# A change to a kernel

A Trainium2 kernel in raw Bass. Each change is traced through the code before it is run; then its result is given, and at the end why.

## The inputs

From the reference program:

~~~python
D_MODEL = 1024
BATCH = 1
SEQ = 512
DEPTH = 1
HEAD_DIM = 64
N_MIXERS = 4
GROUP_WIDTH = D_MODEL // N_MIXERS
N_GROUP_HEADS = GROUP_WIDTH // HEAD_DIM
BLOCK = 128
RMS_EPS = 1e-6
SWA_WINDOW = 128
SWA_KV_HEADS = N_GROUP_HEADS // 2
POOL_WINDOWS = (2, 4, 8, 16)
POOL_GROUP_CH = GROUP_WIDTH // len(POOL_WINDOWS)
CMP_LEN = 32
CMP_STRIDE = 16
SEL_BLOCK = 64
NSA_TOP_N = 16
NSA_WINDOW = 512
NSA_FORCE = 1e4
DN_CONV = 4
DN_CHUNK = 64
N_EXPERT_GROUPS = 4
EXPERTS_PER_GROUP = 4
EXPERT_TOP_K = 2
D_EXPERT = D_MODEL // 2
IN_SIZES = (GROUP_WIDTH, SWA_KV_HEADS * HEAD_DIM, SWA_KV_HEADS * HEAD_DIM,
            GROUP_WIDTH,
            GROUP_WIDTH, 6 * HEAD_DIM, 3 * N_GROUP_HEADS,
            3 * GROUP_WIDTH, GROUP_WIDTH, N_GROUP_HEADS, N_GROUP_HEADS)
IN_WIDTH = sum(IN_SIZES)
IN_OFFSETS = tuple(int(o) for o in np.cumsum(IN_SIZES)[:-1])
kernel_name = 'hybrid_parallel_heads_hier_moe'
F32 = jnp.float32
~~~

## The kernel

This version passes the check below. Parts that the changes do not touch are left out, as marked.

~~~python
import itertools
from contextlib import ExitStack
import concourse.bass as bass
from concourse import mybir
F32 = mybir.dt.float32
BF16 = mybir.dt.bfloat16
I32 = mybir.dt.int32
U32 = mybir.dt.uint32
ALU = mybir.AluOpType
ACT = mybir.ActivationFunctionType
AX = mybir.AxisListType
P = 128
D = 1024
KT = D // P
S = 512
ST = S // P
HD = 64
# ... lines 18 to 32 left out
NCMP = (S - CMP_LEN) // CMP_STRIDE + 1
CH = 64
NCH = S // CH
G, EG = 4, 4
E = G * EG
F = 512
FT = F // P
# ... lines 40 to 53 stand in the diff
ZBA = 256 + 8
class Link:
    def __init__(self, eng, done):
        self.eng, self.done, self.n = eng, done, 0
    def __call__(self, ins):
        self.n += 1
        ins.then_inc(self.done, 1)
        self.eng.wait_ge(self.done, self.n)
def sbuf_map(nc):
    base = 16512
    tensors = {}
    def at(name, off, shape, dt=F32):
        n = 4 if dt in (F32, I32, U32) else 2
        for x in shape[1:]:
            n *= x
        assert base + off + n <= 229368, (name, off, n)
        tensors[name] = nc.alloc_sbuf_tensor_at(name, shape, dt, offset=base + off)
        return off + (n + 31) // 32 * 32
    K = 1024
# ... lines 73 to 129 left out
    at("x2T", RN + 8 * K, [P, KT, P])
    at("fnb", RN + 12 * K, [P, D])
    at("g1b", RN + 12 * K, [P, D])
    RH = RN + 16 * K
    at("sq", RH + 16 * K, [P, 2, ST, GW])
    at("hT", RH, [P, KT, S])
    at("yT", RH, [P, KT, S])
    o = at("hidm", RH, [P, F])
    o = at("hidT", o, [P, FT, P])
    o = at("yo", o, [P, D])
    o = at("sg", o, [P, F])
    o = at("g2s", o, [P, 512])
    o = at("g2m", o, [P, D])
# ... lines 143 to 150 stand in the diff
                     ("M1", [P, ST, E]), ("M2", [P, ST, E]), ("chosen", [P, ST + 1, E]), ("earlier", [P, ST + 1, E]), ("rank", [P, ST, E]),
                     ("count", [P, E]), ("xe", [P, E]), ("t16", [P, E]), ("incl", [P, E]), ("bb", [P, E]),
                     ("w1t", [P, ST]), ("w2t", [P, ST]), ("slotf", [P, 2, ST]), ("rf", [P, 1 + EXTRA + E]),
                     ("key", [P, E]), ("versus", [P, E, E]), ("size", [P, E]), ("pad", [P, E]), ("tile0", [P, E])):
        o2 = at(n, o2, shape)
# ... lines 156 to 161 stand in the diff
    o2 = at("route_i", o2, [P, 1 + EXTRA + E], I32)
    o2 = at("list", o2, [P, E + EXTRA], U32)
    o2 = at("g2q", o2, [P, 256])
    assert o2 <= RH + 16 * K + 20 * K + 8 * K
    for n, w in (("aqT", 2), ("akT", 1), ("plT", 2), ("cqT", 2), ("kcvT", 1), ("kselT", 1), ("kwinT", 1)):
        o = at(n, o, [P, w, S])
# ... lines 168 to 212 left out
def build(nc, A, out):
    ctx = ExitStack()
    T = sbuf_map(nc)
# ... lines 216 to 245 left out
    rden = stat("rden", 4)
    esk = stat("esk", 4)
    nmc, dnc, rdc = (stat(n, 2, ST, 2) for n in ("nmc", "dnc", "rdc"))
    one = stat("one", 1)
    rmod = stat("rmod", 2, KT)
    rshift, rA = rmod[:, 0], rmod[:, 1]
    PS = [ctx.enter_context(nc.psum_tensor(f"ps{i}", [P, 512], F32)) for i in range(8)]
    sems = {}
    dve_link, pool_link = [None], [None]
    def sem(name):
        if name not in sems:
            sems[name] = ctx.enter_context(nc.semaphore(name))
        return sems[name]
# ... lines 259 to 265 left out
    idf, idb, cols = T["idf"], T["idb"], T["cols"]
# ... lines 267 to 295 left out
        at = POINTS.index(point)
# ... lines 297 to 306 left out
        at = POINTS.index(point)
# ... lines 308 to 324 left out
    def bank_empty(eng, n):
        who, k = out_count[n]
        eng.wait_ge(sem("proj_out_" + who), k)
    def all_out(eng, n):
        for who in ("act", "dve"):
            k = max([c for w, c in out_count[:n + 1] if w == who])
            eng.wait_ge(sem("proj_out_" + who), k)
    def empty_item(eng, scalar, n):
# ... lines 333 to 337 left out
        if name == "cin":
            if j >= 2:
                eng.wait_ge(sem("conv_done"), j - 1)
# ... lines 341 to 427 left out
        link = dve_link[0]
# ... lines 429 to 465 left out
        link = dve_link[0]
# ... lines 467 to 482 left out
        link = dve_link[0]
# ... lines 484 to 504 left out
    def act_cmp_evict(act):
        act.wait_ge(sem("compressed_pe"), COMPRESSED["cmp_tr"])
        nc.scalar.activation(T["pTc"][:], PROBS[0][:, :], ACT.Copy).then_inc(sem("compressed_act"), 1)
# ... lines 508 to 586 left out
        link = dve_link[0]
# ... lines 588 to 592 left out
        link = dve_link[0]
# ... lines 594 to 631 left out
    def act_attention_step(act, s):
# ... lines 633 to 650 left out
        if TR_LAG <= s < NPS + TR_LAG:
# ... lines 652 to 656 left out
            for b in range(2):
                act.wait_ge(sem("prob_tr"), 2 * w + b + 1)
                nb = nk // P
                a.activation(T["pTr"][:, w % 2, b, 0:nb, :].rearrange("p j c -> p (j c)"), PROBS[b][:, 0:nk],
                             ACT.Copy).then_inc(sem("pT_out"), 1)
# ... lines 662 to 688 left out
    def act_dn_norm(act):
        act.wait_ge(sem("var"), 3)
        nc.scalar.activation(rso, sso, ACT.Sqrt).then_inc(sem("sd"), 1)
# ... lines 692 to 702 left out
    def pool_windows(pool, n):
        g = nc.gpsimd
        link = pool_link[0]
# ... lines 706 to 712 left out
        for p0, p1, c in (((0, P, 0), (0, P, 1)), ((HD, P, 0), (0, P, 1)), ((0, P, 1),), ((HD, P, 1),))[n]:
            g.tensor_copy(dst[p0:p1, c, 0:s], src[p0:p1, c, 0:s])
            link(g.tensor_tensor(dst[p0:p1, c, s:S], src[p0:p1, c, s:S], src[p0:p1, c, 0:S - s], ALU.add))
        p0, p1, c = HD * (n % 2), HD * (n % 2) + HD, n // 2
        pool.wait_ge(sem("cnt"), 1)
        link(g.tensor_scalar(d[p0:p1, c, w:S], dst[p0:p1, c, w:S], 1.0 / w, 0.0, ALU.mult, ALU.add))
        link(g.tensor_tensor(d[p0:p1, c, 0:w], dst[p0:p1, c, 0:w], poolrec[p0:p1, 0:w], ALU.mult))
        g.tensor_tensor(d[p0:p1, c, :], d[p0:p1, c, :], x[p0:p1, c, :], ALU.subtract).then_inc(sem("pool_d"), 1)
        pool.wait_ge(sem("pool_d"), n + 1)
    xn2_d = nc.dram_tensor("xn2_rows", [S, D], F32).ap()
    mod_d = nc.dram_tensor("mod_rows", [2, D], F32).ap()
    yo_d = nc.dram_tensor("expert_rows", [ROWS, D], F32).ap()
# ... lines 725 to 744 stand in the diff
            q.dma_start(gu[b][:, n], v[e]).then_inc(sem(f"gu_in{b}"), 16)
    def load_down(q, e, b):
        q.dma_start(dn[b][:], wd_v[e]).then_inc(sem(f"dn_in{b}"), 16)
    def sync_moe(sp):
# ... lines 749 to 754 left out
        sp.wait_ge(sem("compressed_dve"), COMPRESSED["kc_out"])
        sp.wait_ge(sem("pool_mm"), 2)
        for w, view in enumerate(first_v):
# ... lines 758 to 764 stand in the diff
            sp.dma_start(mod_d[w].rearrange("(k p) -> p k", p=P), c, allow_slow_non_contiguous=True
                         ).then_inc(sem("mod_moved"), 16)
        for i in range(ST):
            if i == 3:
                sp.wait_ge(sem("oproj_mm"), ST)
                for b in range(2):
                    load_down(sp, b, b)
            sp.wait_ge(sem("x2"), i + 1)
# ... lines 773 to 784 left out
        sp.wait_ge(sem("routing"), ROUTING["experts"])
        expert = {}
        for n in range(NBUF, E + 1):
            if n < E:
                at_rank = 1 + EXTRA + ORDER[n]
                expert[n] = sp.value_load(T["route_i"][0:1, at_rank:at_rank + 1], min_val=0, max_val=E - 1)
                if n == NBUF:
                    for part in range(4):
                        if part < 3:
                            sp.wait_ge(sem("first_gu_mm"), part + 1)
                        else:
                            sp.wait_ge(sem("gu_mm"), 1)
# ... lines 797 to 799 left out
                else:
                    if n == E - 1:
                        sp.wait_ge(sem("dn_mm"), n - NBUF)
                        load_down(sp, expert[n - 1], (n - 1) % NBUF)
                    sp.wait_ge(sem("gu_mm"), n - NBUF + 1)
                    load_gate_up(sp, expert[n], n % NBUF)
            if n > NBUF and n != E - 1:
                sp.wait_ge(sem("dn_mm"), n - NBUF)
                load_down(sp, expert[n - 1], (n - 1) % NBUF)
        sp.wait_ge(sem("gu_mm"), E - 1)
        sp.dma_start(T["fnb"][:], A["final_norm"].partition_broadcast(P)).then_inc(sem("fn_in"), 16)
        sp.wait_ge(sem("routing"), ROUTING["route_i"])
        n_extra = sp.value_load(T["route_i"][0:1, 0:1], min_val=0, max_val=EXTRA)
# ... lines 813 to 818 left out
        for i in range(ST):
            sp.wait_ge(sem("final"), i + 1)
            sp.dma_start(out[0, i * P:(i + 1) * P, :], T["x2"][:, i, :]).then_inc(sem("out_st"), 16)
        sp.wait_ge(sem("out_st"), 16 * ST)
    def pe_rows(pe, n, b, came):
# ... lines 824 to 831 left out
        ins.then_inc(sem("xg_tr"), 1)
# ... lines 833 to 838 left out
    def pe_gate_up(pe, n, b):
        w_in = gu[buffer_of(n)]
        pe.wait_ge(sem(f"gu_in{buffer_of(n)}"), 32 * loads_of(n) + (96 if n >= NBUF and not buffer_of(n) else 0))
# ... lines 842 to 859 left out
        ins.then_inc(sem("gu_mm"), 1)
# ... lines 861 to 865 left out
    def pe_down(pe, n):
# ... lines 867 to 869 left out
        pe.wait_ge(sem("yo_d"), n + 1)
        m = rows_of(n)
        if small(n):
            parts = P // m
            per = FT // parts
            d = D // parts
# ... lines 876 to 880 left out
        else:
            for f in range(FT):
                for w in range(2):
# ... lines 884 to 889 stand in the diff
            act.wait_ge(sem("xg_tr"), n + 1)
        else:
            act.wait_ge(sem("first_half"), 1)
        scale, shift = (rA, rshift) if n else (A2, mod[:, 24:32])
        m = rows_of(n)
# ... lines 895 to 898 left out
    def act_silu(act, n, b):
        act.wait_ge(sem("gu_mm"), n + 1)
        m = F * rows_of(n) // P
        nc.scalar.activation(T["sg"][:, 0:m], PS[2 * b][:, 0:m], ACT.Silu).then_inc(sem("sg"), 1)
    def act_hidden(act, n, b):
        act.wait_ge(sem("hid_tr"), n + 1)
        m = F * rows_of(n) // P
        nc.scalar.activation(T["hidT"][:].rearrange("p a b -> p (a b)")[:, 0:m], PS[2 * b][:, 0:m],
                             ACT.Copy).then_inc(sem("hidT"), 1)
    def act_output(act, n):
        act.wait_ge(sem("yo_d"), n + 2)
        start = TILE_START[ORDER[n] if n < E else n]
        m = rows_of(n)
        d = D * m // P
        for s in range(P // m):
            act.dma_start(yo_d[start:start + m, s * d:(s + 1) * d], T["yo"][m * s:m * s + m, 0:d]
                          ).then_inc(sem("yo_st"), 16)
    def dve_rows(dve, n):
# ... lines 917 to 919 left out
        dve.wait_ge(sem("xg_tr"), n + 1)
        m = rows_of(n)
# ... lines 922 to 925 left out
    def dve_product(dve, n, b):
        dve.wait_ge(sem("sg"), n + 1)
        if small(n):
            f = F * rows_of(n) // P
            ins = nc.vector.tensor_tensor(T["hidm"][:, 0:f], T["sg"][:, 0:f], PS[2 * b][:, f:2 * f], ALU.mult)
        else:
            ins = nc.vector.tensor_tensor(T["hidm"][:], T["sg"][:], PS[2 * b + 1][:, :], ALU.mult)
        ins.then_inc(sem("hidm"), 1)
# ... lines 934 to 939 stand in the diff
            g = {512: T["g2s"], 256: T["g2q"]}[d]
            ins = nc.vector.tensor_tensor(T["yo"][:, 0:d], PS[4][:, 0:d], g[:], ALU.mult)
        else:
            for w in range(2):
# ... lines 944 to 956 stand in the diff
            for n in range(2):
                ins = nc.tensor.matmul(PS[2 * (i % 2) + n][:, :], T["yT"][:, k, i * P:(i + 1) * P],
# ... lines 959 to 970 left out
    def pe_moe(pe):
# ... lines 972 to 975 left out
        for i in range(ST + 1):
            if i < ST:
                if i >= 2:
                    pe.wait_ge(sem("x2"), i - 1)
# ... lines 980 to 983 left out
                ins.then_inc(sem("oproj_mm"), 1)
# ... lines 985 to 988 left out
            if i >= 1:
                w = i - 1
                pe.wait_ge(sem("x2"), w + 1)
# ... lines 992 to 1003 left out
        pe.wait_ge(sem("routing"), ROUTING["before_tile"])
        rank = PS[4][:, 0:(ST + 1) * E]
        t.matmul(rank, T["before"][:], T["chosen"][:].rearrange("p i e -> p (i e)"), start=True, stop=False)
        t.matmul(rank, T["ones"][:], T["earlier"][:].rearrange("p i e -> p (i e)"), start=False,
                 stop=True).then_inc(sem("routing_pe"), 1)
        pe.wait_ge(sem("routing"), ROUTING["first_rows"])
# ... lines 1010 to 1015 left out
        ins.then_inc(sem("xg_tr"), 1)
        pe.wait_ge(sem("routing"), ROUTING["second_rows"])
# ... lines 1018 to 1020 left out
        ins.then_inc(sem("routing_pe"), 1)
        pe_gate_up(pe, 0, 0)
        pe.wait_ge(sem("routing"), ROUTING["places"])
        for n in range(2):
            for i in range(ST):
                ins = t.matmul(PS[5][:, 64:64 + E + EXTRA], T["in_row"][:, n, i, :], T["in_tile"][:, n, i, :],
                               start=(n + i == 0), stop=(n == 1 and i == ST - 1))
        ins.then_inc(sem("routing_pe"), 1)
        pe_rows(pe, 1, 1, 16)
        for n in range(1, E):
# ... lines 1031 to 1033 left out
                pe_down(pe, n - 1)
            pe_gate_up(pe, n, b)
            if n + 1 < E:
# ... lines 1037 to 1052 stand in the diff
            act.wait_ge(sem("x2"), i + 1)
            if i:
                act.wait_ge(sem("ss"), ST + i)
            a.activation(T["sqs"][:], T["x2"][:, i, :], ACT.Square, accum_out=ss2[:, i:i + 1]).then_inc(sem("ss"), 1)
            act.wait_ge(sem("var"), 3 + i + 1)
            a.activation(rstd2[:, i:i + 1], ss2[:, i:i + 1], ACT.Sqrt).then_inc(sem("sd"), 1)
# ... lines 1059 to 1061 left out
            for n in range(2):
                a.activation(T["x2T"][:, 4 * n:4 * n + 4, :].rearrange("p a b -> p (a b)"), PS[4 + n][:, :],
                             ACT.Copy).then_inc(sem("x2T"), 1)
        act.wait_ge(sem("oproj_mm"), ST)
        act.wait_ge(sem("ada_out"), HPS - 4)
        for name, m in (("g2m", P), ("g2s", 64), ("g2q", 32)):
            d = D * m // P
            for s in range(P // m):
                ins = a.activation(T[name][m * s:m * s + m, :], T["g2b"][m * s:m * s + m, s * d:(s + 1) * d], ACT.Copy)
        ins.then_inc(sem("g2_moved"), 1)
        act.wait_ge(sem("exp_in"), 1)
        a.activation(T["eg"][:], T["eg"][:], ACT.Exp).then_inc(sem("exp_out"), 1)
        act.wait_ge(sem("exp_in"), 2)
        a.activation(T["ed"][:], T["ed"][:], ACT.Exp).then_inc(sem("exp_out"), 1)
        act_rows(act, 0)
        act_silu(act, 0, 0)
        act_rows(act, 1)
# ... lines 1079 to 1099 stand in the diff
                act.wait_ge(sem("ss"), 2 * ST + i)
            a.activation(T["sqs"][:], T["x2"][:, i, :], ACT.Square, accum_out=ss[:, i:i + 1]).then_inc(sem("ss"), 1)
            act.wait_ge(sem("var"), 3 + ST + i + 1)
            a.activation(rstd[:, i:i + 1], ss[:, i:i + 1], ACT.Sqrt).then_inc(sem("sd"), 1)
    def dve_moe(dve):
        v = nc.vector
        link = dve_link[0]
        dve.wait_ge(sem("wr_in"), 96)
        v.tensor_tensor(T["wrA"][:], T["wr"][:], A2.unsqueeze(2).broadcast_to([P, KT, 20]),
                        ALU.mult).then_inc(sem("wrA"), 1)
        for i in range(ST):
            dve.wait_ge(sem("oproj_mm"), i + 1)
            dve.wait_ge(sem(f"xr_in{i % 2}"), 16 * (i // 2 + 1))
            for n in range(2):
                link(v.tensor_tensor(T["x2"][:, i, n * 512:(n + 1) * 512], PS[2 * (i % 2) + n][:, :],
                                     T["g1b"][:, n * 512:(n + 1) * 512], ALU.mult))
            v.tensor_tensor(T["x2"][:, i, :], T["x2"][:, i, :], T["xr"][:, i % 2], ALU.add).then_inc(sem("x2"), 1)
            c = slice(i, i + 1)
            dve.wait_ge(sem("ss"), ST + i + 1)
            v.tensor_scalar(ss2[:, c], ss2[:, c], 1.0 / D, EPS, ALU.mult, ALU.add).then_inc(sem("var"), 1)
# ... lines 1120 to 1146 left out
        v.tensor_tensor(T["eg"][:], rg, wide(mx), ALU.subtract).then_inc(sem("exp_in"), 1)
# ... lines 1148 to 1156 left out
        v.tensor_tensor(T["ed"][:], mx, m1, ALU.subtract).then_inc(sem("exp_in"), 1)
# ... lines 1158 to 1166 left out
        ins.then_inc(sem("routing"), 1)
        dve.wait_ge(sem("routing_pe"), ROUTING_PE["rank_mm"])
        rank, cnt, xe, t16, incl, bb = (T[n][:] for n in ("rank", "count", "xe", "t16", "incl", "bb"))
# ... lines 1170 to 1174 left out
            ins = v.tensor_scalar(T["in_row"][:, 0, i, :], T["row_n"][:], r16[:, i, 0:1], rstd2[:, i:i + 1],
                                  ALU.is_equal, ALU.mult)
        ins.then_inc(sem("routing"), 1)
        v.tensor_tensor(T["in_row"][:, 1], T["row_n"][:].unsqueeze(1).broadcast_to([P, ST, P]),
                        r16[:, :, 1:2].broadcast_to([P, ST, P]), ALU.is_equal).then_inc(sem("routing"), 1)
        link(v.tensor_copy(cnt, PS[4][:, ST * E:(ST + 1) * E]))
        key, versus, order, pad, tile0 = (T[n][:] for n in ("key", "versus", "size", "pad", "tile0"))
# ... lines 1182 to 1186 left out
        link(v.tensor_tensor(versus, order.unsqueeze(1).broadcast_to([P, E, E]), e1.unsqueeze(2).broadcast_to([P, E, E]),
                             ALU.is_equal))
        link(v.tensor_tensor(versus, versus, e1.unsqueeze(1).broadcast_to([P, E, E]), ALU.mult))
        link(v.tensor_reduce(T["rf"][:, 1 + EXTRA:1 + EXTRA + E], versus, AX.X, ALU.add))
        v.tensor_copy(T["route_i"][:, 1 + EXTRA:1 + EXTRA + E],
                      T["rf"][:, 1 + EXTRA:1 + EXTRA + E]).then_inc(sem("routing"), 1)
        link(v.tensor_scalar(tile0, order, float(P), None, ALU.mult))
        for m, n in enumerate(STEPS_DOWN):
            less = float(SIZES[n - 1] - SIZES[n])
            link(v.tensor_scalar(t16, order, -float(n), 0.0, ALU.add, ALU.max))
            link(v.scalar_tensor_tensor(tile0, t16, -less, tile0, ALU.mult, ALU.add))
            if m:
                link(v.tensor_scalar(t16, order, n - 0.5, less, ALU.is_gt, ALU.mult))
# ... lines 1200 to 1206 stand in the diff
        for m in (2, 3, 4):
            link(v.tensor_scalar(t16, cnt, float(m * P), None, ALU.is_gt))
            link(v.tensor_tensor(xe, xe, t16, ALU.add))
        link(v.memset(t16, 0.0))
        link(v.tensor_tensor_scan(incl, xe, t16, 0.0, ALU.add, ALU.add))
        link(v.tensor_tensor(bb, incl, xe, ALU.subtract))
        link(v.tensor_scalar(bb, bb, TILE_START[E] / P - 1.0, float(P), ALU.add, ALU.mult))
        link(v.tensor_tensor(bb, bb, tile0, ALU.subtract))
        wide_pad = pad.unsqueeze(1).broadcast_to([P, ST, E])
        link(v.tensor_tensor(e16[:], rank, wide_pad, ALU.add))
        link(v.scalar_tensor_tensor(e16[:], e16[:], float(P), wide_pad, ALU.is_ge, ALU.mult))
        link(v.tensor_tensor(rank, rank, e16[:], ALU.add))
        link(v.tensor_scalar(e16[:], rank, float(P), None, ALU.is_ge))
        link(v.scalar_tensor_tensor(r16, e16[:], -float(P), rank, ALU.mult, ALU.add))
        for m in (2, 3, 4):
            link(v.tensor_scalar(T["s16"][:], rank, float(m * P), None, ALU.is_ge))
            link(v.scalar_tensor_tensor(r16, T["s16"][:], -float(P), r16, ALU.mult, ALU.add))
        v.memset(T["yo"][:, 0:1], 0.0).then_inc(sem("yo_d"), 1)
        v.memset(T["yo"][:, 1:2], 0.0).then_inc(sem("yo_st"), 16)
        dve_rows(dve, 0)
        dve.wait_ge(sem("routing_pe"), ROUTING_PE["second_list_mm"])
        v.tensor_copy(T["list"][:, 1:2], PS[5][:, 0:1]).then_inc(sem("routing"), 1)
# ... lines 1229 to 1232 left out
            link(v.tensor_tensor(T["s16"][:], e16[:], T[m][:], ALU.mult))
            link(v.tensor_reduce(T["slotf"][:, n, :], T["s16"][:], AX.X, ALU.add))
            link(v.tensor_tensor(T["s16"][:], r16, T[m][:], ALU.mult))
            link(v.tensor_reduce(T["place"][:, n, :], T["s16"][:], AX.X, ALU.add))
        link(v.tensor_tensor(T["first"][:], T["slotf"][:], T["place"][:], ALU.subtract))
        for n in range(2):
            for i in range(ST):
                v.tensor_scalar(T["in_row"][:, n, i, :], T["row_n"][:], T["place"][:, n, i:i + 1], None, ALU.is_equal)
                ins = v.tensor_scalar(T["in_tile"][:, n, i, :], T["tile_n"][:], T["first"][:, n, i:i + 1],
                                      T["tok"][:, i:i + 1], ALU.is_equal, ALU.mult)
        ins.then_inc(sem("routing"), 1)
        dve.wait_ge(sem("routing_pe"), ROUTING_PE["list_mm"])
        v.tensor_copy(T["list"][:, 2:E + EXTRA], PS[5][:, 66:64 + E + EXTRA]).then_inc(sem("routing"), 1)
        dve_product(dve, 0, 0)
        dve_rows(dve, 1)
        w1, w2, ed = T["w1t"][:], T["w2t"][:], T["ed"][:]
        dve.wait_ge(sem("exp_out"), 1)
        link(v.tensor_reduce(w1, T["eg"][:], AX.X, ALU.add))
        dve.wait_ge(sem("exp_out"), 2)
        link(v.scalar_tensor_tensor(w1, ed, 1.0, w1, ALU.add, ALU.mult))
# ... lines 1253 to 1262 stand in the diff
            link(v.tensor_tensor(one_of, one_of, move, ALU.add))
            link(v.tensor_tensor(two, two, move, ALU.subtract))
        v.tensor_copy(T["slot"][:], T["slotf"][:]).then_inc(sem("routing"), 1)
        link(v.tensor_copy(T["rf"][:, 0:1], incl[:, E - 1:E]))
        for x in range(EXTRA):
# ... lines 1268 to 1274 stand in the diff
            dve_product(dve, n, n % 2)
# ... lines 1276 to 1299 stand in the diff
            v.tensor_scalar(ss[:, c], ss[:, c], 1.0 / D, EPS, ALU.mult, ALU.add).then_inc(sem("var"), 1)
            dve.wait_ge(sem("sd"), 3 + ST + i + 1)
            link(v.reciprocal(rstd[:, c], rstd[:, c]))
            v.scalar_tensor_tensor(x, x, rstd[:, c], T["fnb"][:], ALU.mult, ALU.mult).then_inc(sem("final"), 1)
    def pool_moe(pool):
        g = nc.gpsimd
        at = bass.IndirectOffsetOnAxis
        for b in range(2):
            pool.wait_ge(sem(f"xn2_st{b}"), 32)
        def gather(n):
            slot = ORDER[n] if n < E else n
            b = n % 2 if n < E else 0
            m = rows_of(n)
            g.indirect_dma_start(T["xg"][0:m, b, :], None, xn2_d,
                                 at(ap=T["list"][0:m, slot:slot + 1], axis=0)).then_inc(sem(f"xg_in{b}"), 16)
        for n in range(1, E):
            if n in (1, 2):
                pool.wait_ge(sem("routing"), ROUTING[("second_list", "list")[n - 1]])
            if n >= 2:
# ... lines 1319 to 1325 stand in the diff
                pool.wait_ge(sem("yo_st"), 16 * STORED[E])
            pool.wait_ge(sem("xg_tr"), n)
# ... lines 1328 to 1344 stand in the diff
            if n in (3, 4, 5):
                sp.wait_ge(sem("ada_mm"), ADA_ROWS[{3: 0, 4: 1, 5: 3}[n]])
            elif n > 5:
                sp.wait_ge(sem("ada_used"), n - 5)
            to, signal, _ = ada_slot(n)
            sp.dma_start(to, ada_v[:, :, n * 512:(n + 1) * 512]).then_inc(signal, 16)
# ... lines 1351 to 1356 left out
        for g, (a, b) in enumerate(WIN_GROUPS):
            moved = {0: "aq", OFF["ckv"]: "ckv"}.get(a)
            if moved:
                for f, to in MOVED[moved]:
                    f, to = a + HD * f, a + HD * to
                    sp.dma_start(weights(to, HD), win_v[:, :, f:f + HD]).then_inc(sem(f"win_in{g}"), 16)
# ... lines 1363 to 1367 left out
        for name, o in (("g1b", 2 * D), ("g2b", 5 * D)):
            sp.dma_start(T[name][:], A["b_ada"][0, o:o + D].partition_broadcast(P)).then_inc(sem("gb_in"), 16)
        for n in range(4, HPS):
            load_ada(n)
            if n == 5:
# ... lines 1373 to 1375 left out
                for c, name in ((slice(0, G), "w_route_group"), (slice(G, G + E), "w_route_expert")):
                    sp.dma_start(T["wr"][:, :, c],
                                 A[name][0].rearrange("(k p) e -> p k e", p=P)).then_inc(sem("wr_in"), 16)
                sp.dma_start(T["rb"][:, 0:G], A["b_route_group"][0].partition_broadcast(P)).then_inc(sem("wr_in"), 16)
# ... lines 1380 to 1385 stand in the diff
                                 T["zero"][:].unsqueeze(1).broadcast_to([P, D // P, P])).then_inc(sem("yo_zero"), 16)
        sp.wait_ge(sem("ada_used"), HPS - 4)
        w1v = A["cmp_w1"][0].rearrange("b (l d) e -> b d l e", d=HD)
        sp.dma_start(T["w1"][0:HD], w1v[0]).then_inc(sem("w1_in"), 16)
        sp.dma_start(T["w1"][HD:P], w1v[1]).then_inc(sem("w1_in"), 16)
        sp.dma_start(T["w2"][0:HD], A["cmp_w2"][0, 0]).then_inc(sem("w1_in"), 16)
        sp.dma_start(T["w2"][HD:P], A["cmp_w2"][0, 1]).then_inc(sem("w1_in"), 16)
# ... lines 1393 to 1402 left out
    def _(pool):
        link = pool_link[0] = Link(pool, sem("pool_step"))
# ... lines 1405 to 1412 left out
        g.memset(one, 1.0).then_inc(sem("ident"), 1)
# ... lines 1414 to 1435 left out
        select(T["before"][:], [[1, P]], -1, -1, 0.0)
        link(g.iota(T["cnt_i"][:], pattern=[[1, 16]], base=1, channel_multiplier=0))
        link(g.iota(T["jm_i"][:], pattern=[[1, 4]], base=-16, channel_multiplier=0))
# ... lines 1439 to 1446 stand in the diff
                link(ins)
        ins.then_inc(sem("masks"), 1)
# ... lines 1449 to 1452 left out
        link(g.tensor_scalar(T["pinned"][:], T["e1"][:], -1.0, float(E - 1), ALU.mult, ALU.add))
        for e in range(NBUF):
            link(g.memset(T["pinned"][:, e:e + 1], (NBUF - e) * 1e5))
# ... lines 1456 to 1471 left out
        def sl_decays(i):
            if i >= 1:
                pool.wait_ge(sem("dec_mm"), i)
            g.tensor_tensor(T["asl"][:], T["sl"][:].unsqueeze(1).broadcast_to([P, H, P]),
                            ga[:, i, :].unsqueeze(2).broadcast_to([P, H, P]), ALU.mult).then_inc(sem("asl"), 1)
# ... lines 1477 to 1505 left out
    def _(act):
        link = Link(act, sem("act_step"))
# ... lines 1508 to 1526 left out
        a.activation(rstd, ss, ACT.Sqrt).then_inc(sem("sd"), 1)
        for k in range(KT):
            act.wait_ge(sem("xT"), k + 1)
            a.activation(T["hT"][:, k, :], PS[k % 4][:, :], ACT.Copy).then_inc(sem("xT_out"), 1)
# ... lines 1531 to 1539 left out
        for n in range(FIRST):
            if items[n][2] == "act":
                empty_items([n])
            if n == ST:
# ... lines 1544 to 1550 left out
                a.activation(sp2, sp2, ACT.Ln, bias=one).then_inc(sem("sp_ln"), 1)
# ... lines 1552 to 1563 left out
        a.activation(rqk, sqk, ACT.Sqrt).then_inc(sem("sd"), 1)
        empty_items(items_within(0, LEAD))
        for i in range(ST):
# ... lines 1567 to 1570 left out
            a.activation(T["qdT"][:].rearrange("p a b -> p (a b)"), PS[0][0:HD, :], ACT.Copy).then_inc(sem("qT_out"), 1)
# ... lines 1572 to 1579 left out
            a.activation(T["uu"][:].rearrange("p a b -> p (a b)"), PS[4][:, :], ACT.Copy).then_inc(sem("uu0"), 1)
            act.wait_ge(sem("inT_tr"), i + 1)
            a.activation(T["inT"][:].rearrange("p a b -> p (a b)"), PS[0][:, :], ACT.Copy).then_inc(sem("inT_out"), 1)
            empty_items(items_at(i, "ut"))
            for lv in range(1, LEVELS + 1):
                act.wait_ge(sem("y_mm"), 5 * i + lv)
                a.activation(T["yy"][:].rearrange("p a b -> p (a b)"), PS[1][:, :], ACT.Copy).then_inc(sem("yy"), 1)
                empty_items(items_at(i, f"y{lv}") + items_at(i, f"d{lv}"))
            act.wait_ge(sem("w_mm"), i + 1)
            a.activation(T["wT"][:].rearrange("p a b -> p (a b)"), PS[0][0:HD, :], ACT.Copy).then_inc(sem("wT_out"), 1)
# ... lines 1590 to 1592 left out
            a.activation(T["osb"][:, i, :], PS[1][:, 0:GW], ACT.Copy).then_inc(sem("o_out"), 1)
# ... lines 1594 to 1609 left out
    def _(dve):
        v = nc.vector
        link = dve_link[0] = Link(dve, sem("dve_step"))
# ... lines 1613 to 1628 left out
        v.tensor_scalar(ss, ss, 1.0 / D, EPS, ALU.mult, ALU.add).then_inc(sem("var"), 1)
# ... lines 1630 to 1640 left out
        for half in range(2):
            dve.wait_ge(sem("ada_mm"), ADA_COLS[2 + half])
            ks = slice(4 * half, 4 * half + 4)
            to = mod[:, 0:16].rearrange("p (w k) -> p w k", w=2)[:, :, ks]
# ... lines 1645 to 1687 left out
        def square_sums(n):
            dve.wait_ge(sem("qk_sq"), n + 1)
            v.tensor_reduce(sqk[:, :, 4 * n:4 * n + 4], T["sq"][:, n].rearrange("p i (h d) -> p i h d", h=H),
                            AX.X, ALU.add).then_inc(sem("sq_sum"), 1)
# ... lines 1692 to 1776 left out
        for i in range(ST):
# ... lines 1778 to 1794 left out
            v.tensor_tensor(tt[:], tt[:], idf[:].unsqueeze(1).broadcast_to([P, H, P]), ALU.add).then_inc(sem("tt"), 1)
# ... lines 1796 to 1798 left out
            for lv in range(1, LEVELS + 1):
                point(i, f"y{lv}")
                dve.wait_ge(sem("du_mm"), 5 * i + lv)
                v.tensor_tensor(flat(uu), flat(uu), PS[3][:, :], ALU.subtract).then_inc(sem("uu"), 1)
                if lv < 5:
                    dve.wait_ge(sem("dt_mm"), 4 * i + lv)
                    v.tensor_tensor(flat(tt), flat(tt), PS[2][:, :], ALU.subtract).then_inc(sem("tt"), 1)
# ... lines 1806 to 1815 left out
            for hf in range(2):
# ... lines 1817 to 1821 left out
                else:
                    point(i, f"v{hf}")
                    dve.wait_ge(sem("vn_mm"), c)
                    v.tensor_tensor(T["vnew"][pb], T["u"][pb], PS[1][pb, GW:2 * GW], ALU.subtract).then_inc(sem("vnew"), 1)
# ... lines 1826 to 1868 left out
    def _(pe):
# ... lines 1870 to 1883 left out
        def ada_cols(n):
            pe.wait_ge(sem("ada_row"), ADA_TURN.index(n) + 1)
            w = n // 2
            t.transpose(PS[6 + n % 2][:, w * P:(w + 1) * P], T[f"acc{w}"][:, 0:P], idf[:]).then_inc(sem("ada_mm"), 1)
# ... lines 1888 to 1896 left out
        t.transpose(PS[7][:, 0:123], T["small"][0:123, :], idf[0:123, 0:123]).then_inc(sem("small_tr"), 1)
# ... lines 1898 to 2147 left out
~~~

## The check

Each version is built for the chip and then run in the instruction-level simulator with its race detector on. The run must end, and the outputs must be finite and agree with the reference within bounds. A version can fail by a data race, a semaphore race, a deadlock, NaN or inf, wrong values, a read of memory that it has not written, or a refusal by the build. The simulator fills memory that was never written with NaN and refuses most reads of bytes that still belong to an earlier tile.

## Change 1, to the kernel above

~~~diff
--- before.py
+++ after.py
@@ -40,14 +40,26 @@
 EXTRA = 12
 NBUF = 3
 ROUTING = {"before_tile": 1, "first_rows": 2, "second_rows": 3, "experts": 4, "second_list": 5,
-           "places": 6, "list": 7, "w12": 8, "slots": 9, "route_i": 10}
+           "places": 6, "list": 7, "w12": 8, "onehots": 9, "slots": 10, "route_i": 11}
 ROUTING_PE = {"rank_mm": 1, "second_list_mm": 2, "list_mm": 3}
 SIZES = [128] * 8 + [64] * 4 + [32] * 4
-TILE_START = [sum(SIZES[:n]) for n in range(E - 1)]
-OTHER_ROWS = sum(SIZES[:E - 1]) + P * EXTRA
-TILE_START += [OTHER_ROWS] + [sum(SIZES[:E - 1]) + P * n for n in range(EXTRA)]
-ROWS = OTHER_ROWS + SIZES[E - 1]
 BIG = SIZES.count(P)
+CHIP = 3
+ORDER = list(range(NBUF))
+_big, _less = list(range(NBUF, BIG)), list(range(E - CHIP - 1, BIG - 1, -1))
+while _big:
+    ORDER += [_less.pop(0), _big.pop(0)]
+ORDER += _less + list(range(E - CHIP, E))
+MID = ORDER[E - CHIP - 1]
+EXTRA_ROW = sum(SIZES[:E - CHIP])
+MID_ROW = EXTRA_ROW + P * EXTRA
+CHIP_ROW = MID_ROW + SIZES[MID]
+ZERO_ROW = sum(SIZES[:MID])
+TILE_START = [MID_ROW if n == MID else sum(SIZES[:n]) for n in range(E - CHIP)]
+TILE_START += [CHIP_ROW + sum(SIZES[E - CHIP:n]) for n in range(E - CHIP, E)]
+TILE_START += [EXTRA_ROW + P * n for n in range(EXTRA)]
+ROWS = CHIP_ROW
+ONEHOT_AT = 3
 STEPS_DOWN = [n for n in range(1, E) if SIZES[n] < SIZES[n - 1]]
 EPS = 1e-6
 NEG = -1e30
@@ -143,8 +155,10 @@
     assert o <= RH + 16 * K
     o = RH + 16 * K
     at("ada2", o, [P, KT, 512])
+    at("yc", o + 4 * K, [P, D])
     o2 = at("xg", o, [P, 2, D])
     o2 = at("xgT", o2, [P, KT, P])
+    at("diag", o2 + 832, [P, ST, P])
     for n, shape in (("lg", [P, ST, 20]), ("mx", [P, ST]), ("mn", [P, ST]), ("m1", [P, ST]), ("ed", [P, ST]),
                      ("t4", [P, ST, 4]), ("eg", [P, ST, 4]), ("ohg", [P, ST, 4]), ("oh1", [P, ST, 4]),
                      ("oh2", [P, ST, 4]), ("le", [P, ST, 4]), ("e16", [P, ST, E]), ("s16", [P, ST, E]),
@@ -156,6 +170,7 @@
     o2 = at("place", o2, [P, 2, ST])
     o2 = at("first", o2, [P, 2, ST])
     o2 = at("r16", o2, [P, ST, E])
+    at("back", o2 + 2 * K, [P, S])
     o2 = at("in_row", o2, [P, 2, ST, P])
     o2 = at("in_tile", o2, [P, 2, ST, E + EXTRA])
     o2 = at("slot", o2, [P, 2, ST], U32)
@@ -725,20 +740,15 @@
     wg_v, wu_v = (A[n][0].rearrange("g e (p k) f -> (g e) p k f", p=P) for n in ("w_gate", "w_up"))
     wd_v = A["w_down"][0].rearrange("g e (k p) d -> (g e) p k d", p=P)
     gu, dn = [T[f"gu{b}"] for b in range(NBUF)], [T[f"dn{b}"] for b in range(NBUF)]
-    ORDER = list(range(NBUF))
-    big, less = list(range(NBUF, BIG)), list(range(E - 2, BIG - 1, -1))
-    while big:
-        ORDER.append(less.pop(0))
-        ORDER.append(big.pop(0))
-    ORDER += less + [E - 1]
-    LAST = ORDER[-1]
     def rows_of(n):
         return SIZES[ORDER[n]] if n < E else P
     def small(n):
         return rows_of(n) < P
+    def on_chip(n):
+        return E - CHIP <= n < E
     STORED = [1]
     for n in range(E + EXTRA):
-        STORED.append(STORED[-1] + P // rows_of(n))
+        STORED.append(STORED[-1] + (0 if on_chip(n) else P // rows_of(n)))
     first_v = [A[n][0].rearrange("g e (k p) f -> (g e) p k f", p=P)[0] for n in ("w_gate", "w_up")]
     def load_gate_up(q, e, b):
         for n, v in enumerate((wg_v, wu_v)):
@@ -758,7 +768,7 @@
             sp.dma_start(gu[0][:, w], view).then_inc(sem("gu_in0"), 16)
         sp.wait_ge(sem("pv_mm"), NPS)
         load_gate_up(sp, 1, 1)
-        sp.wait_ge(sem("yo_zero"), 16 * EXTRA)
+        sp.wait_ge(sem("yo_zero"), 16 * (EXTRA + 1))
         load_down(sp, 2, 2)
         sp.wait_ge(sem("wrA"), 1)
         for w, c in enumerate((mod[:, 24:32], A2)):
@@ -884,6 +894,27 @@
                     ins = nc.tensor.matmul(PS[4 + w][:, :], T["hidT"][:, f, :], w_in[:, f, w * 512:(w + 1) * 512],
                                            start=(f == 0), stop=(f == FT - 1))
         ins.then_inc(sem("dn_mm"), 1)
+    def pe_onehot(pe):
+        pe.wait_ge(sem("routing"), ROUTING["onehots"])
+        pe.wait_ge(sem("yo_d"), ONEHOT_AT + 1)
+        for i in range(ST):
+            ins = nc.tensor.transpose(PS[5][:, i * P:(i + 1) * P], T["in_row"][:, 0, i, :], idf[:])
+        ins.then_inc(sem("routing_pe"), 1)
+    def pe_back(pe):
+        pe.wait_ge(sem("routing"), ROUTING["route_i"])
+        pe.wait_ge(sem("exp_out"), 3)
+        for i in range(ST):
+            pe.wait_ge(sem(f"y_in{i}"), 16)
+            if i == 2:
+                pe.wait_ge(sem("yo_d"), E + 1)
+            for w in range(2):
+                nc.tensor.matmul(PS[2 * i + w][:, :], T["diag"][:, i, :], T["y2"][:, i, w * 512:(w + 1) * 512],
+                                 start=True, stop=False)
+            pe.wait_ge(sem("yo_d"), E + 1)
+            for w in range(2):
+                ins = nc.tensor.matmul(PS[2 * i + w][:, :], T["back"][:, i * P:(i + 1) * P],
+                                       T["yc"][:, w * 512:(w + 1) * 512], start=False, stop=True)
+            ins.then_inc(sem("oproj_mm"), 1)
     def act_rows(act, n):
         if n:
             act.wait_ge(sem("mod_moved"), 48)
@@ -934,6 +965,17 @@
     def dve_output(dve, n):
         dve.wait_ge(sem("g2_moved"), 1)
         dve.wait_ge(sem("dn_mm"), n + 1)
+        if on_chip(n):
+            dve.wait_ge(sem("yo_d"), E - CHIP + 1)
+            dve.wait_ge(sem("xg_tr"), E)
+            if n == E - 1:
+                nc.vector.memset(T["yc"][0:32, :], 0.0)
+            to = slice(32 * (n - E + CHIP + 1), 32 * (n - E + CHIP + 2))
+            for w in range(4):
+                rows, c = slice(32 * w, 32 * w + 32), slice(256 * w, 256 * w + 256)
+                ins = nc.vector.tensor_tensor(T["yc"][to, c], PS[4][rows, 0:256], T["g2q"][rows, :], ALU.mult)
+            ins.then_inc(sem("yo_d"), 1)
+            return
         dve.wait_ge(sem("yo_st"), 16 * STORED[n])
         if small(n):
             d = D * rows_of(n) // P
@@ -944,13 +986,16 @@
                 c = slice(w * 512, (w + 1) * 512)
                 ins = nc.vector.tensor_tensor(T["yo"][:, c], PS[4 + w][:, :], T["g2m"][:, c], ALU.mult)
         ins.then_inc(sem("yo_d"), 1)
-    def extras(eng, body):
+    def extra_count(eng):
         eng.wait_ge(sem("routing"), ROUTING["route_i"])
-        n_extra = eng.value_load(T["route_i"][0:1, 0:1], min_val=0, max_val=EXTRA)
-        for x in range(EXTRA):
-            with eng.If(n_extra > x):
-                body(x, E + x)
-        return n_extra
+        return eng.value_load(T["route_i"][0:1, 0:1], min_val=0, max_val=EXTRA)
+    def extras(eng, n_extra, body, last=None):
+        with eng.If(n_extra > 0):
+            for x in range(EXTRA):
+                with eng.If(n_extra > x):
+                    body(x, E + x)
+            if last:
+                last()
     Y_ORDER = (0, 1, 6, 7, 2, 3, 4, 5)
     def output_products(i, ks):
         for k in ks:
@@ -1037,16 +1082,24 @@
                 pe_rows(pe, n + 1, 1 - b, 16 * ((n + 2) // 2))
             if n == 1:
                 pe.wait_ge(sem("routing"), ROUTING["list"])
+            if n - 1 == ONEHOT_AT:
+                pe_onehot(pe)
+            if n - 2 == ONEHOT_AT:
+                pe.wait_ge(sem("exp_out"), 3)
             if n < E - 1:
                 pe_down(pe, n - 1)
         pe_hidden(pe, E - 1, 1)
         pe_down(pe, E - 1)
+        pe_back(pe)
+        n_extra = extra_count(pe)
         def extra(x, n):
+            if x == 0:
+                pe.wait_ge(sem("x3"), ST)
             pe_rows(pe, n, 0, 16 * (E // 2 + x))
             pe_gate_up(pe, n, 0)
             pe_hidden(pe, n, 0)
             pe_down(pe, n)
-        extras(pe, extra)
+        extras(pe, n_extra, extra)
     def act_moe(act):
         a = nc.scalar
         for i in range(ST):
@@ -1079,21 +1132,26 @@
         for n in range(1, E):
             b = n % 2
             act_hidden(act, n - 1, 1 - b)
-            if n == E - 1:
-                act_output(act, n - 1)
             act_silu(act, n, b)
             if n + 1 < E:
                 act_rows(act, n + 1)
+            if n - 1 == ONEHOT_AT:
+                act.wait_ge(sem("routing_pe"), ROUTING_PE["list_mm"] + 1)
+                a.activation(T["back"][:], PS[5][:, :], ACT.Copy).then_inc(sem("exp_out"), 1)
+            if not on_chip(n - 1):
                 act_output(act, n - 1)
+            if n == 3:
+                n_extra = extra_count(act)
         act_hidden(act, E - 1, 1)
-        act_output(act, E - 1)
-        act.wait_ge(sem("yo_zero"), 16 * EXTRA)
         def extra(x, n):
             act_rows(act, n)
             act_silu(act, n, 0)
             act_hidden(act, n, 0)
+            if n == E:
+                act.wait_ge(sem("yo_zero"), 16 * (EXTRA + 1))
             act_output(act, n)
-        extras(act, extra)
+        extras(act, n_extra, extra, lambda: act.wait_ge(sem("x3"), 2 * ST))
+        a.activation(rden[:, 0:1], one, ACT.Sqrt)
         for i in range(ST):
             act.wait_ge(sem("x3"), i + 1)
             if i:
@@ -1200,7 +1258,9 @@
                 link(v.tensor_tensor(pad, pad, t16, ALU.add))
             else:
                 link(v.tensor_scalar(pad, order, n - 0.5, less, ALU.is_gt, ALU.mult))
-        link(v.tensor_scalar(t16, order, E - 1.5, float(OTHER_ROWS - sum(SIZES[:E - 1])), ALU.is_gt, ALU.mult))
+        link(v.tensor_scalar(t16, order, E - CHIP - 0.5, float(CHIP_ROW - EXTRA_ROW), ALU.is_gt, ALU.mult))
+        link(v.tensor_tensor(tile0, tile0, t16, ALU.add))
+        link(v.tensor_scalar(t16, order, float(MID), float(MID_ROW - ZERO_ROW), ALU.is_equal, ALU.mult))
         link(v.tensor_tensor(tile0, tile0, t16, ALU.add))
         link(v.tensor_tensor(cnt, cnt, pad, ALU.add))
         link(v.tensor_scalar(xe, cnt, float(P), None, ALU.is_gt))
@@ -1253,10 +1313,22 @@
         link(v.reciprocal(w1, w1))
         v.tensor_tensor(w2, w1, ed, ALU.mult).then_inc(sem("routing"), 1)
         dve.wait_ge(sem("routing"), ROUTING["w12"])
+        slotf, virtual, mine = T["slotf"][:], T["place"][:], T["first"][:]
+        link(v.tensor_scalar(virtual, slotf, 32.0 - CHIP_ROW, None, ALU.add))
+        for n, w in enumerate((w1, w2)):
+            for i in range(ST):
+                ins = v.tensor_scalar(T["in_row"][:, n, i, :], T["row_n"][:], virtual[:, n, i:i + 1], w[:, i:i + 1],
+                                      ALU.is_equal, ALU.mult)
+        link(ins)
+        v.tensor_tensor(T["in_row"][:, 0], T["in_row"][:, 0], T["in_row"][:, 1], ALU.add).then_inc(sem("routing"), 1)
+        link(v.tensor_scalar(mine, slotf, CHIP_ROW - 0.5, None, ALU.is_gt))
+        link(v.scalar_tensor_tensor(virtual, slotf, -float(ZERO_ROW), mine, ALU.add, ALU.mult))
+        link(v.tensor_tensor(slotf, slotf, virtual, ALU.subtract))
+        link(v.tensor_scalar(mine, mine, -1.0, 1.0, ALU.mult, ALU.add))
+        link(v.tensor_tensor(w1, w1, mine[:, 0], ALU.mult))
+        link(v.tensor_tensor(w2, w2, mine[:, 1], ALU.mult))
         swap, move = T["mx"][:], T["mn"][:]
-        link(v.tensor_scalar(t16, order, float(LAST), None, ALU.is_equal))
-        link(v.tensor_tensor(T["s16"][:], T["M1"][:], t16.unsqueeze(1).broadcast_to([P, ST, E]), ALU.mult))
-        link(v.tensor_reduce(swap, T["s16"][:], AX.X, ALU.add))
+        link(v.tensor_scalar(swap, T["slotf"][:, 0, :], MID_ROW - 0.5, None, ALU.is_gt))
         for one_of, two in ((w1, w2), (T["slotf"][:, 0, :], T["slotf"][:, 1, :])):
             link(v.tensor_tensor(move, two, one_of, ALU.subtract))
             link(v.tensor_tensor(move, move, swap, ALU.mult))
@@ -1268,7 +1340,11 @@
             link(v.tensor_scalar(t16, incl, float(x), None, ALU.is_le))
             link(v.tensor_reduce(T["rf"][:, 1 + x:2 + x], t16, AX.X, ALU.add))
         link(v.tensor_scalar(T["rf"][:, 1:1 + EXTRA], T["rf"][:, 1:1 + EXTRA], float(E - 1), None, ALU.min))
-        v.tensor_copy(T["route_i"][:, 0:1 + EXTRA], T["rf"][:, 0:1 + EXTRA]).then_inc(sem("routing"), 1)
+        link(v.tensor_copy(T["route_i"][:, 0:1 + EXTRA], T["rf"][:, 0:1 + EXTRA]))
+        for i in range(ST):
+            ins = v.tensor_scalar(T["diag"][:, i, :], idf[:], w2[:, i:i + 1], None, ALU.mult)
+        ins.then_inc(sem("routing"), 1)
+        n_extra = extra_count(dve)
         for n in range(1, E):
             if n == E - 1:
                 dve_output(dve, n - 1)
@@ -1276,24 +1352,40 @@
             if n + 1 < E:
                 dve_rows(dve, n + 1)
                 dve_output(dve, n - 1)
+            if n == E - 2:
+                dve.wait_ge(sem("y1_in"), 16 * ST)
+                for i in range(ST):
+                    x = T["x2"][:, i, :]
+                    ins = v.scalar_tensor_tensor(x, T["y1"][:, i, :], w1[:, i:i + 1], x, ALU.mult, ALU.add)
+                link(ins)
         dve_output(dve, E - 1)
+        for i in range(ST):
+            dve.wait_ge(sem("oproj_mm"), ST + i + 1)
+            for w in range(2):
+                x = T["x2"][:, i, w * 512:(w + 1) * 512]
+                ins = v.tensor_tensor(x, PS[2 * i + w][:, :], x, ALU.add)
+            ins.then_inc(sem("x3"), 1)
         def extra(x, n):
             dve_rows(dve, n)
             dve_product(dve, n, 0)
             dve_output(dve, n)
-        n_extra = extras(dve, extra)
-        dve.wait_ge(sem("y1_in"), 16 * ST)
-        with dve.If(n_extra > 0):
+        def extra_rows_back():
+            late, late2 = T["first"][:], T["place"][:]
+            dve.wait_ge(sem("x3"), ST)
+            link(v.tensor_scalar(late, T["slotf"][:], EXTRA_ROW - 0.5, None, ALU.is_gt))
+            link(v.tensor_scalar(late2, T["slotf"][:], MID_ROW - 0.5, None, ALU.is_gt))
+            link(v.tensor_tensor(late, late, late2, ALU.subtract))
+            link(v.tensor_tensor(late[:, 0], late[:, 0], w1, ALU.mult))
+            link(v.tensor_tensor(late[:, 1], late[:, 1], w2, ALU.mult))
             dve.wait_ge(sem("y1_in"), 2 * 16 * ST)
-        for i in range(ST):
-            x = T["x2"][:, i, :]
-            ins = v.scalar_tensor_tensor(x, T["y1"][:, i, :], w1[:, i:i + 1], x, ALU.mult, ALU.add)
-        link(ins)
+            for i in range(ST):
+                x = T["x2"][:, i, :]
+                link(v.scalar_tensor_tensor(x, T["y1"][:, i, :], late[:, 0, i:i + 1], x, ALU.mult, ALU.add))
+                dve.wait_ge(sem(f"y_in{i}"), 32)
+                v.scalar_tensor_tensor(x, T["y2"][:, i, :], late[:, 1, i:i + 1], x, ALU.mult,
+                                       ALU.add).then_inc(sem("x3"), 1)
+        extras(dve, n_extra, extra, extra_rows_back)
         dve.wait_ge(sem("fn_in"), 16)
-        for i in range(ST):
-            x = T["x2"][:, i, :]
-            dve.wait_ge(sem(f"y_in{i}"), 16)
-            v.scalar_tensor_tensor(x, T["y2"][:, i, :], w2[:, i:i + 1], x, ALU.mult, ALU.add).then_inc(sem("x3"), 1)
         for i in range(ST):
             c, x = slice(i, i + 1), T["x2"][:, i, :]
             dve.wait_ge(sem("ss"), 2 * ST + i + 1)
@@ -1319,7 +1411,7 @@
                 pool.wait_ge(sem("xg_tr"), n - 1)
             gather(n)
         def rows_back(n, signal, i):
-            g.indirect_dma_start(T[f"y{n + 1}"][:, i, :], None, yo_d if n else yo_d[0:OTHER_ROWS, :],
+            g.indirect_dma_start(T[f"y{n + 1}"][:, i, :], None, yo_d if n else yo_d[0:MID_ROW, :],
                                  at(ap=T["slot"][:, n, i:i + 1], axis=0)).then_inc(sem(signal), 16)
         def extra(x, n):
             if x == 0:
@@ -1328,17 +1420,21 @@
             gather(n)
             pool.wait_ge(sem("yo_st"), 16 * STORED[n + 1])
         pool.wait_ge(sem("routing"), ROUTING["slots"])
-        pool.wait_ge(sem("yo_st"), 16 * STORED[E - 1])
+        pool.wait_ge(sem("gu_mm"), E - CHIP + 1)
+        pool.wait_ge(sem("yo_st"), 16 * STORED[E - CHIP - 1])
         for i in range(ST):
             rows_back(0, "y1_in", i)
-        n_extra = extras(pool, extra)
-        with pool.If(n_extra > 0):
-            pool.wait_ge(sem("y1_in"), 16 * ST)
+        pool.wait_ge(sem("yo_st"), 16 * STORED[E - CHIP])
+        for i in range(ST):
+            rows_back(1, f"y_in{i}", i)
+        def all_rows_back():
+            pool.wait_ge(sem("x3"), ST)
             for i in range(ST):
+                pool.wait_ge(sem("y1_in"), 16 * ST)
                 rows_back(0, "y1_in", i)
-        pool.wait_ge(sem("yo_st"), 16 * STORED[E])
-        for i in range(ST):
-            rows_back(1, f"y_in{i}", i)
+                pool.wait_ge(sem(f"y_in{i}"), 16)
+                rows_back(1, f"y_in{i}", i)
+        extras(pool, extra_count(pool), extra, all_rows_back)
     @block.sync
     def _(sp):
         def load_ada(n):
@@ -1380,6 +1476,9 @@
                 sp.dma_start(T["rb"][:, G:20], A["b_route_expert"][0].partition_broadcast(P)).then_inc(sem("wr_in"), 16)
             if n == 7:
                 sp.wait_ge(sem("hT_pool"), KT // 2)
+                m = SIZES[MID]
+                sp.dma_start(yo_d[ZERO_ROW:ZERO_ROW + m, :].rearrange("p (a b) -> p a b", b=P),
+                             T["zero"][0:m].unsqueeze(1).broadcast_to([m, D // P, P])).then_inc(sem("yo_zero"), 16)
                 for x in range(EXTRA):
                     r = TILE_START[E + x]
                     sp.dma_start(yo_d[r:r + P, :].rearrange("p (a b) -> p a b", b=P),
@@ -1439,8 +1538,13 @@
         link(g.iota(T["e128_i"][:], pattern=[[P, E]], base=0, channel_multiplier=0))
         link(g.iota(T["tok_i"][:], pattern=[[P, ST]], base=0, channel_multiplier=1))
         link(g.iota(T["row_i"][:], pattern=[[1, P]], base=0, channel_multiplier=0))
-        edges = [0] + STEPS_DOWN + [E - 1, E, E + EXTRA]
-        runs = [(a, b, (SIZES + [P] * EXTRA)[a]) for a, b in zip(edges, edges[1:])]
+        runs, a = [], 0
+        while a < E + EXTRA:
+            b, step = a + 1, max(1, (TILE_START + [0])[a + 1] - TILE_START[a])
+            while b < E + EXTRA and TILE_START[b] - TILE_START[b - 1] == step:
+                b += 1
+            runs.append((a, b, step))
+            a = b
         for a, b, step in runs:
             ins = g.iota(T["tile_i"][:, a:b], pattern=[[step, b - a]], base=TILE_START[a], channel_multiplier=0)
             if b < E + EXTRA:
~~~

### Trace

1. The diff, in order.
 - Constants: `ROUTING` gains "onehots" (9), so slots is 10 and route_i 11. `CHIP = 3`; ORDER, MID, TILE_START and ROWS are rebuilt.
 - Map: `yc`, `diag` and `back` are laid over older tensors.
 - `on_chip` and STORED: on-chip tiles are not stored. `yo_zero` now counts 13 DMAs.
 - PE: `pe_onehot` (PS[5]) and `pe_back` (PS[0..7], `oproj_mm`).
 - DVE: `dve_output` on-chip branch, new routing arithmetic, `diag`, y1 addition moved, x3 additions from PSUM, `extra_rows_back`.
 - ACT: `back` copy, earlier `extra_count`, a Sqrt before the tail.
 - `extras`: an outer `If(n_extra > 0)` with an optional `last()` inside.
 - Pool: gathers earlier; `all_rows_back`. Sync: one more zeroing DMA. Iota runs rebuilt.

2. Constants. `_big` = 3..7 and `_less` = 12,11,10,9,8, so ORDER = 0,1,2,12,3,11,4,10,5,9,6,8,7,13,14,15 and MID = 7. EXTRA_ROW = 1024+256+32 = 1312, MID_ROW = 2848, CHIP_ROW = ROWS = 2976, ZERO_ROW = 896. For order 13, tile0 is 1312+1664 = 2976; for order 7 it is 896+1952 = 2848. Both agree with TILE_START. The iota runs come out as (0,7,128), (7,8,1), (8,13,64), (13,16,32), (16,28,128), covering all 28 columns.

3. Does `diag` destroy live scratch? From the end of xgT: lg 320 bytes, mx/mn/m1/ed to 448, t4..le to 832, then e16, s16, M1, M2, chosen, earlier, rank, count and xe end at 2880. `diag` is 2048 bytes, 832 to 2880. t16 and incl lie beyond it. The final uses of the covered tensors precede it on DVE, and the PE reads of chosen/earlier are ordered by the `rank_mm` wait.

4. Does `back` overwrite a live operand? in_row is 4096 bytes and `back` is its second half. The sum reading in_row[:, 1] increments routing to 9. PE waits for that before the transposes, and ACT waits for routing_pe 4 before writing. The order holds.

5. `yc` occupies xg[:, 1]. The last gather there is n=15; `dve.wait_ge(sem("xg_tr"), E)` needs 16, reached after its transposes. Extra gathers use b=0. Rows 32..127 come from three tiles and rows 0..31 from the memset. The one-hot value `slotf + 32 - 2976` can hit 0..31 for MID rows 96..127, but those rows of `yc` are zero.

6. PS[5] during one-hot work: at PE n=4, yo_d ≥ 4 means output 2 is evacuated. Tile 3 is ORDER 12, 32 rows, read from PS[4] only. Before pe_down(4), PE waits exp_out 3, following the ACT copy. No bank conflict shows.

7. Slots. On-chip slots become 896, a zeroed row, with weight 0. MID entries are swapped to the second choice, so `yo_d[0:MID_ROW]` bounds the first. Zeroing completes before load_down(2), which precedes the gathers through pe_down(2) and the later stores.

8. Gathers: gu_mm ≥ 14 covers tiles 0..13. Where y1 and y2 lie is in left-out lines. STORED[12] covers outputs 0..11 and STORED[13] includes MID. DVE waits for y1_in 64 at n=14, needing nothing from PE n=15, so there is no cycle.

9. `pe_back`: banks 0..3 were last read by products and hidden copies that pe_down(15) must follow, though its wait lines are left out. PS[4] and PS[5] wait for yo_d 17, equal to initial 1 plus 16 outputs. oproj_mm goes from 4 to 8 and DVE waits 5..8. Each bank gets its own start and stop.

10. Conditional code against counters kept in Python. `Link.__call__` does `self.n += 1`, attaches one increment and emits `wait_ge(self.done, self.n)`. The count advances when the code is built, whether or not the branch runs. Does a link call now sit inside an If? `extra_rows_back` is passed as `last`, and `extras` calls it under `with eng.If(n_extra > 0)`. It has five `link(...)` calls for late/late2 and one per i in range(4): nine. Its `link` is `dve_link[0]`, the same object used by the rest of dve_moe.

11. Is there a link after the If? The final loop has `link(v.reciprocal(rstd[:, c], rstd[:, c]))`. Let N be the Python count before extras. The first reciprocal waits dve_step ≥ N+10. With n_extra = 0 the nine increments are skipped, so dve_step reaches N+1 after the reciprocal and the wait never passes. The old If held only a `wait_ge`, with every link outside it, so the passing code lacked this skew. The printed `dve_product` and `dve_output` use plain then_inc; parts of `dve_rows` are left out.

12. Could something else make up nine increments? `extras` has no Else, and no printed line adds to dve_step outside Link. ACT and SP then wait for `var` and `final`; at best DVE stays stuck after the first reciprocal, so x is never scaled.

13. Which branch does the drawn input take? n_extra is `incl[:, E-1]`, the number of overflow tiles past sorted capacities 128×8, 64×4, 32×4. These total 1408 rows for 1024 assignments and look fitted to the usual skewed draw, with extras as fallback. The counts themselves are not printed. If n_extra > 0, all nine links run and the counts match; x3 reaches 8, y1_in 128 and y_in 32, consistently with their waits.

14. Remaining: ACT's added Sqrt writes rden, long unused, from `one`. PE's extra path waits x3 ≥ 4 before reusing banks. ACT's yo_zero wait now precedes its first extra store. These hold.

15. Weighing: the overlays, slot arithmetic and bank reuse close on the printed lines. The one fault is the nine link counts inside the conditional, certain to stall Vector whenever no expert overflows, which the sizes suggest is the ordinary case. The forecast is a hang at the first reciprocal of the final normalisation; a pass would need an input with overflow.

Verdict before the run: it deadlocks (chance of passing: 25 in 100).

### Result

The version deadlocked.

~~~text
DeadlockException: Deadlock detected!
simulate(): machine quiescent with 16 timeline(s) still parked — deadlock:
  core 0 I-2404: parked on SemWait { wait: SyncWait { sync_type: semaphore, id: 184, ant_name: Some("var"), wait_mode: sem_ge_imm, wait_value: Some(9), wait_reg: None }, receive_overhead_ns: 8 }
  core 0 I-4153: parked on SemWait { wait: SyncWait { sync_type: semaphore, id: 226, ant_name: Some("dve_step"), wait_mode: sem_ge_imm, wait_value: Some(328), wait_reg: None }, receive_overhead_ns: 7 }
  core 0 I-7630: parked on SemWait { wait: SyncWait { sync_type: semaphore, id: 97, ant_name: Some("barrier_Pool_Activation_PE_DVE_SP_release"), wait_mode: sem_ge_imm, wait_value: Some(1), wait_reg: None }, receive_overhead_ns: 12 }
[cut]
~~~

## Trying a fix

Steps 10 and 11 found this fault. I-4153 is parked on `dve_step` 328, the skewed reciprocal wait; I-2404 on `var` 9 is ACT's second tail pass. The nine conditional links need a count of their own; `routing`, finished at 11, supplies it without another semaphore.

~~~diff
--- before.py
+++ after.py
@@ -1371,4 +1371,6 @@
             dve_output(dve, n)
         def extra_rows_back():
+            link = Link(dve, sem("routing"))
+            link.n = ROUTING["route_i"]
             late, late2 = T["first"][:], T["place"][:]
             dve.wait_ge(sem("x3"), ST)
~~~

The skipped branch no longer advances the shared Python count, so each final reciprocal waits for increments that always run. If the branch runs, its links count 12 to 20 on `routing`, after DVE has waited for 11; no printed wait asks for more. The risk is a left-out use of `routing`, or wrong values or a late race hidden by the hang. The slot and one-hot arithmetic closes on the printed lines, so a pass is likely. Chance of passing: 84 in 100.

The patched version passed the check.

The run confirms that the tail no longer waits on the skipped increments; the patched version was not run on a chip. The patch cures the fault and gives up no printed overlap or part of the change. That `routing` is "finished at 11" rests partly on left-out lines, though `ROUTING` ends there. If the overflow branch was skipped, as is likely, counts 12 to 20 were not exercised. No other printed place shows the slip.

## Why change 1 failed

`self.n += 1` in `Link.__call__` runs while the kernel is built; the increment runs only if the branch is taken. Before the change, `dve_moe` kept its printed links outside any `If`. The rule comes from the printed code of `Link` and from `If` being a branch that is decided at run time. On a chip a skipped branch would leave the same unsatisfiable wait, and the Trainium skill's page on debugging hangs names that as a usual cause of a hang (not run).

The trace in hindsight. The forecast was right, and steps 10 and 11 decided it. Step 13 guessed the branch from the sizes, since the counts are not printed; the deadlock supports it. Steps 8, 9 and 11 named left-out lines (placement of y1 and y2, waits of `pe_down`, parts of `dve_rows`), and step 14's "long unused" for `rden` also rests on them. The pass of the patched version says no more of the overflow branch, which likely did not run.

To carry over. When a change moves calls to a helper that counts at build time into a runtime `If`, compare the count with the increments made when the branch is skipped, and look for the next wait outside that uses the same semaphore.
